# A change to a kernel

A Trainium2 kernel in raw Bass. Each change is traced through the code before it is run; then its result is given, and at the end why.

## The inputs

From the reference program:

~~~python
D_MODEL = 1024
BATCH = 1
SEQ = 512
DEPTH = 1
N_META = 16
D_MIX = D_MODEL
GLA_HEADS = 4
GLA_DK = D_MIX // 4 // GLA_HEADS
GLA_DV = D_MIX // 2 // GLA_HEADS
GLA_RANK = 16
GLA_TAU = 16.0
GLA_CHUNK = 64
GLA_PAD = GLA_CHUNK - N_META
SWA_HEADS = 8
SWA_KV_HEADS = 2
SWA_GROUP = SWA_HEADS // SWA_KV_HEADS
SWA_HD = D_MIX // 2 // SWA_HEADS
SWA_WINDOW = 128
SWA_BLOCK = 128
ROPE_DIM = SWA_HD // 4
ROPE_THETA = 500000.0
D_FF = 4 * D_MODEL
EPS = 1e-5
IN_SIZES = (GLA_HEADS * GLA_DK,
            GLA_HEADS * GLA_DK,
            GLA_HEADS * GLA_DV,
            GLA_HEADS * GLA_DV,
            GLA_RANK,
            SWA_HEADS * SWA_HD,
            SWA_KV_HEADS * SWA_HD,
            SWA_KV_HEADS * SWA_HD)
D_IN = sum(IN_SIZES)
CHUNK = 64
Q_BLOCK = 128
EPS_2 = 1e-6
DA_HEADS = 8
DA_HEAD_DIM = 64
DA_WIDTH = DA_HEADS * 2 * DA_HEAD_DIM
ROPE_THETA_2 = 10000.0
ML_HEADS = 4
ML_WIDTH = D_MODEL
ML_HEAD_DIM = ML_WIDTH // ML_HEADS
CONV_WIDTH = 4
D_FF_2 = 2816
def setup_inputs(seed=0):
    out = dict(first_inputs(seed))
    for name, value in second_inputs(seed + 1).items():
        if name != "x":
            out[name + "_2"] = value
    return out
def setup_inputs(seed=0):
    import zlib
    import numpy as np
    out = dict(_drawn_inputs(seed))
    spreads = {}
    factors = {'norm_mix_w': 2.874,
     'gla_norm_w': 5.855,
     'sinks': 64.0,
     'norm_ff_w': 3.049,
     'lambda_q1_2': 23.524,
     'lambda_k1_2': 64.0,
     'lambda_q2_2': 4.304,
     'lambda_k2_2': 2.802,
     'g_subln_2': 4.623,
     'conv_b_2': 8.0,
     'ml_skip_2': 8.0,
     'g_mlnorm_2': 7.05,
     'g_ff2_2': 3.032}
    for name, (base, spread) in spreads.items():
        noise = np.random.default_rng([zlib.crc32(name.encode()), seed]).standard_normal(out[name].shape)
        drawn = base * np.exp(spread * noise) if base else spread * noise
        out[name] = __import__('jax').numpy.asarray(drawn.astype(out[name].dtype))
    for name, factor in factors.items():
        out[name] = (out[name] * factor).astype(out[name].dtype)
    return out
~~~

## The kernel

This version passes the check below. Parts that the changes do not touch are left out, as marked.

~~~python
from contextlib import ExitStack
import numpy as np
import concourse.bass as bass
from concourse import mybir
F32 = mybir.dt.float32
F32R = mybir.dt.float32r
I32 = mybir.dt.int32
ALU = mybir.AluOpType
ACT = mybir.ActivationFunctionType
AX = mybir.AxisListType
P = 128
T = 512
META = 16
D = 1024
KT = D // P
# ... lines 16 to 24 left out
AH, AHD = 8, 64
# ... lines 26 to 40 left out
IN2 = ([("q", P * j) for j in range(8)] + [("k", D + P * j) for j in range(7)] + [("v", 2 * D + P * j) for j in range(8)]
# ... lines 42 to 57 left out
C_SIDE = C_IN2 + len(IN2)
C_QKV = C_SIDE + len(SIDE)
# ... lines 60 to 83 left out
    after = np.zeros((P, P), np.float32)
# ... lines 85 to 110 left out
def build(nc, t, out):
    ctx = ExitStack()
    with ctx:
# ... lines 114 to 117 left out
        bank = [ctx.enter_context(nc.psum_tensor(f"bank{b}", [P, T], F32)) for b in range(8)]
# ... lines 119 to 166 left out
        chunk_hi, chunk_lo, chunk_done = sem("chunk_hi"), sem("chunk_lo"), sem("chunk_done")
# ... lines 168 to 172 left out
        def s(name):
            if name not in S:
                S[name] = sem(name)
            return S[name]
# ... lines 177 to 185 left out
        def source(c):
# ... lines 187 to 197 left out
            if C_IN2 <= c < C_QKV:
                return [(cols(t["w_in_2"][0], (IN2 + SIDE)[c - C_IN2][1]), (0, P))]
# ... lines 200 to 257 left out
        tabs = sb("tabs", [P, 2, META + T])
# ... lines 259 to 264 left out
        on = [tl(41), tl(42), tl(22), tl(23)]
# ... lines 266 to 311 left out
        A, B, E = tiles(0, 8), tiles(8, 8), tiles(32, 8)
# ... lines 313 to 315 left out
        rot2 = [tiles(24, 4), tiles(28, 4), tiles(24, 4), tiles(34, 4)]
        tabs2 = tabs
# ... lines 318 to 323 left out
        xm_t = [tabs[:, k, 0:T] for k in range(2)]
        outst = [xm_t[side_index(n) % 2] if name == "xm" else tl(40 + n % 2) for n, (name, _) in enumerate(SIDE)]
        after = sb("after", [P, P])
        g32 = tl(42)
        f4, b4 = tabs[0:MH, 0, 0:T], tabs[0:MH, 1, 0:T]
# ... lines 329 to 340 left out
        obuf = [tabs[:, :, 0:T], gg[:, :, 0:T]]
# ... lines 342 to 425 left out
        def _(act):
            link = Link(act, s("act_link"))
            A_ = nc.scalar.activation
            def hi(c, static=None):
                static = c if static is None else static
                if isinstance(c, int):
                    if c >= CHUNKS:
                        return
                    if c >= SPLITS:
                        act.wait_ge(chunk_done, c - SPLITS + 1)
                else:
                    i, per, base = c
                    act.wait_ge(chunk_done, i * per + (base - SPLITS + 1))
# ... lines 439 to 441 left out
            def split_hi(n, kt, src, shift=0.0):
                if n > 0 and kt == (2 if n in BESIDE else 0):
                    act.wait_ge(chunk_done, split_last[n - 1] + 1)
# ... lines 445 to 505 left out
            def place(n):
# ... lines 507 to 509 left out
                for k0 in range(0, P, 2 * w):
                    for par_ in range(2):
                        for cp in range(2):
                            src = bank[4 + 2 * par_ + cp][:, :].rearrange("p (c h i) -> p c h i", c=2, h=2)
                            ins = A_(AT[k0:k0 + w, 2 * cp:2 * cp + 2, par_::2, k0 + w:k0 + 2 * w],
                                     src[k0:k0 + w, :, :, k0 + w:k0 + 2 * w], ACT.Copy)
# ... lines 516 to 566 left out
            def sw_exp(b, heads=range(SH)):
# ... lines 568 to 571 left out
                k0 = P if b == 0 else 0
                for u in heads:
                    link(A_(SW[m][:, u, k0:272], SW[m][:, u, k0:272], ACT.Exp, bias=nm[m][:, u:u + 1], accum_out=rs[m][:, u:u + 1]))
                if SH - 1 in heads:
                    A_(rs[m], rs[m], ACT.Copy).then_inc(s("sw_exp"), 1)
            for c, (name, c0) in enumerate(IN1):
# ... lines 578 to 603 left out
                act.wait_ge(chunk_done, c + 1)
# ... lines 605 to 675 left out
            def ffn1_group(g, chunk, last=False):
                hi(*chunk(0))
                for j in range(2):
                    act.wait_ge(chunk_done, 4 * g + (C_FF1 + j + 1))
# ... lines 680 to 686 left out
            def ffn2_group(g, base, hid0, chunk, before_first=None, in_second=None, last=False):
# ... lines 688 to 690 left out
                for j in range(2):
                    act.wait_ge(chunk_done, 6 * g + (base + 2 * j + 1))
# ... lines 693 to 729 left out
            for i, name in enumerate(("c_cos2", "c_sin2")):
                act.dma_start(tabs[:, i, 0:T], t[name]).then_inc(s("const2"), 16)
            act.dma_start(chunked, t["c_chunked"]).then_inc(s("const2"), 16)
            act.dma_start(after[:, :], t["c_after"]).then_inc(s("const2"), 16)
            def rot_dma(bt):
                src = (A, B)[bt // 2][:, 4 * (bt % 2):4 * (bt % 2) + 4, :]
                act.wait_ge(s("in2_out"), 4 * bt + 4)
                if bt == 2:
                    act.wait_ge(s("rot2_done"), 1)
                for r in (0, 64):
                    for a, b in ((0, 32), (32, 0)):
                        act.dma_start(rot2[bt][r + a:r + a + 32, :, :], src[r + b:r + b + 32, :, :])\
                            .then_inc(s(f"rot2_in{bt % 2}"), 16)
            for n, (name, c0) in enumerate(IN2):
                c, j = C_IN2 + n, c0 // P % 8
                hi(c + AHEAD)
                if n in (4, 8, 12):
                    rot_dma(n // 4 - 1)
                if name in PAIRED and c % 2 == 0:
                    continue
                act.wait_ge(chunk_done, c + 1)
                b = bank[n % 4][:, :]
                if name == "q":
                    ins = A_(A[:, j, :], b, ACT.Copy, scale=AHD ** -0.5)
                elif name == "k":
                    ins = A_(B[:, j, :], b, ACT.Copy)
                else:
                    for x in range(2):
                        ins = A_(C[:, 2 * x:2 * x + 2, (j - 1) * P:(j + 1) * P],
                                 bank[(n - 1 + x) % 4][:, :].rearrange("p (b v) -> p b v", b=2), ACT.Copy)
                        if x == 0:
                            ins.then_inc(s("in2_out"), 1)
                ins.then_inc(s("in2_out"), 1)
            def store_side(n, b):
                if n >= 2:
                    act.wait_ge(s(f"spilled{n % 2}"), 16 * (n // 2))
# ... lines 766 to 773 stand in the diff
            def group_squares(g):
                act.wait_ge(s("av_done"), 4 * (g + 1))
                for q in range(4):
                    ins = A_(oa[g % 2][:, q * P:(q + 1) * P], bank[5][:, q * P:(q + 1) * P], ACT.Square, accum_out=ass_[:, q:q + 1])
                ins.then_inc(s("ass_ready"), 1)
            def group_out(g):
                b, hh = divmod(g, 2)
                act.wait_ge(s("oat_done"), g + 1)
                A_(A[:, 4 * hh:4 * hh + 4, b * P:(b + 1) * P], bank[7][:, :].rearrange("p (h q) -> p h q", h=4), ACT.Copy,
                   scale=sc[:, 63:64]).then_inc(s("ya_out"), 1)
            def mixed_out(i):
                b = i // AH
                act.wait_ge(s("at_t"), i + 1)
                if i >= 2:
                    act.wait_ge(s("av_done"), i - 1)
                A_(amT[i % 2][:, 0:b + 1, :], bank[4][:, 0:(b + 1) * P].rearrange("p (b q) -> p b q", q=P), ACT.Copy).then_inc(s("amt_out"), 1)
            def conv_silu(kt):
                act.wait_ge(s("conv"), kt + 1)
                A_(E[:, kt, :], E[:, kt, :], ACT.Silu).then_inc(s("xc_ready"), 1)
            UNITS = NB * AH
            SILU_AT = {20: range(4), 30: range(4, KT)}
            for i in range(UNITS + 1):
                if i < UNITS:
                    b, h = divmod(i, AH)
                    N = (b + 1) * P
                    act.wait_ge(s("at_nm"), i + 1)
                    for c in range(2):
                        p = 2 * (i % 2) + c
                        ins = A_(ex[i % 2][c][:, 0:N], ex[i % 2][c][:, 0:N], ACT.Exp, bias=anm[:, p:p + 1], accum_out=asum[:, p:p + 1])
                    ins.then_inc(s("at_exp"), 1)
                    hi(C_SIDE + i + AHEAD)
# ... lines 805 to 817 left out
                if i < UNITS:
                    act.wait_ge(chunk_done, C_SIDE + i + 1)
# ... lines 820 to 826 left out
            for m in range(3):
# ... lines 828 to 831 left out
                for pair in range(2):
                    c = C_QKV + 2 * m + pair
                    hi(c + AHEAD)
                    for q in range(4):
                        if q < 3:
                            act.wait_ge(s("qkv_done"), 3 * (c - C_QKV) + q + 1)
                        else:
                            act.wait_ge(chunk_done, c + 1)
                        if c == C_QKV and q == 1:
                            act.wait_ge(s("av_done"), UNITS)
                        A_((Ct, B, Dt)[m][:, 4 * pair + q, :], bank[q][:, :], ACT.Copy).then_inc(s("qkv_out"), 1)
# ... lines 843 to 856 left out
            for i in range(8):
# ... lines 858 to 860 left out
                if second:
                    A_(Dv[b].rearrange("p (i v) -> p i v", i=2)[:, :, MHD:MHD + 1], ones[:, 0:2].unsqueeze(2), ACT.Copy)
                A_(heads, bank[i % 4][:, :].rearrange("p (h v) -> p h v", h=2), ACT.Copy).then_inc(s("vt_out"), 1)
            def pa_evac(n):
                hi(C_PA + n + AHEAD)
                act.wait_ge(chunk_done, C_PA + n + 1)
# ... lines 867 to 910 left out
            for n in range(KT):
                A_(B[:, n, :], B[:, n, :], ACT.Sigmoid)
# ... lines 913 to 941 left out
        def _(pe):
# ... lines 943 to 958 left out
            def project(c, out, static=None, filling=None, between=None):
                static = c if static is None else static
                wait_split(c)
                for kt in range(KT):
                    if filling is not None:
                        wait_high(filling, kt)
                        by_high(out, *w(static, kt), xhi[:, kt, :], kt == 0)
                        wait_low(filling, kt)
                        ins = mm(out, w(static, kt)[0], xlo[:, kt, :], start=False, stop=(kt == KT - 1))
                        continue
                    if between is not None:
                        between(kt)
                    ins = three(out, *w(static, kt), xhi[:, kt, :], xlo[:, kt, :], kt == 0, kt == KT - 1)
                return ins
            def project_two(c, outs, filling, lag, between=None):
                wait_split(c)
                for kt in range(KT + lag):
# ... lines 976 to 982 left out
                    elif kt >= lag:
                        k2 = kt - lag
                        ins = three(outs[1], *w(c + 1, k2), xhi[:, k2, :], xlo[:, k2, :], k2 == 0, k2 == KT - 1)
                        if k2 == KT - 1:
                            ins.then_inc(chunk_done, 1)
                    if kt < KT:
                        wait_low(filling, kt)
                        for n in range(2 if lag == 0 else 1):
                            ins = mm(outs[n], w(c + n, kt)[0], xlo[:, kt, :], start=False, stop=(kt == KT - 1))
                            if kt == KT - 1:
                                ins.then_inc(chunk_done, 1)
                    if between is not None:
                        between(kt)
# ... lines 996 to 1017 left out
            def idle_products(n, b=3):
                for _ in range(n):
                    mm(bank[b][:, 0:2 * P], ones[:, :], ones[:, :].unsqueeze(1).to_broadcast([P, 2, P]), start=True, stop=True)
# ... lines 1021 to 1163 left out
            def sw_score(b, n):
# ... lines 1165 to 1167 left out
                k0, at = P if b == 0 else 0, META + (b - 1) * (META + P)
                mm(out[:, k0:272], q, keys_w[r0:r0 + 64, at + k0:at + 272], start=True, stop=True).then_inc(s("sw_s"), 1)
# ... lines 1170 to 1176 left out
            def sw_turn(b, n):
# ... lines 1178 to 1187 left out
                else:
                    k0 = (0, P + META)[kb]
                    for x in range(4):
                        ins = nc.tensor.transpose(out[:, x * P:(x + 1) * P], SW[b % 2][:, 4 * g + x, k0:k0 + P], ident[:, :])
# ... lines 1192 to 1202 left out
            for c, (name, c0) in enumerate(IN1):
# ... lines 1204 to 1213 left out
                else:
                    pairs = {16: lambda kt: sw_pair(0, kt - 1) if kt % 2 else None,
                             18: lambda kt: first_turn(kt // 2) if kt % 2 and kt // 2 < len(turns(0)) else None}.get(c)
                    ins = project(c, out, between=pairs) if c else project_turning(c, out)
# ... lines 1218 to 1220 left out
                if c not in DONE_LATER:
                    ins.then_inc(chunk_done, 2 if paired or c - 1 in DONE_LATER else 1)
# ... lines 1223 to 1270 left out
            def out1_half(n, part):
# ... lines 1272 to 1281 left out
                if kt == KT - 1:
                    ins.then_inc(chunk_done, 1)
# ... lines 1284 to 1295 left out
            for n in range(4, KT):
                project(C_OUT1 + n, out1_bank(n)[:, :]).then_inc(chunk_done, 1)
            def ffn_group(g, base, per, hb, hid0, first, filling=None, static=None, before_down=None, before_third=None, before_fourth=None):
# ... lines 1299 to 1302 left out
                for j in range(2 if first else 0, n1):
# ... lines 1304 to 1309 left out
                    project(c0 + j, bank[j][:, :], static=st + j).then_inc(chunk_done, 1)
                def down(j, x):
                    ins = three(bank[(4 + x) % 8][:, :], *w(st + n1 + j, x), hidhi[:, j, :], hidlo[:, j, :], j == 0, j == 1)
                    if x == KT - 1:
                        ins.then_inc(chunk_done, 1)
# ... lines 1315 to 1375 left out
            spread(3)
            own_parts()
            ffn_group(0, C_FFA, 6, H_base["FFA"], HID0["FFA"], True, 3, C_FFA,
                      before_down=free_banks, before_third=own_total, before_fourth=lambda: spread(2))
            with pe.Fori(0, (G_FF2 - 1) // 2) as i:
                for m in range(2):
                    ffn_group(i * 2 + (1 + m), C_FFA, 6, H_base["FFA"], HID0["FFA"], False, None, C_FFA + 6 + 6 * m)
            pe.wait_ge(H_added, H_base["OUT2"] - 4)
            ada(24, 40)
            norm(4, [])
            ada_turn(2)
            idle_products(1)
            spread(4)
            ada(40, 72)
            for n, (name, _) in enumerate(IN2):
                c, out = C_IN2 + n, bank[n % 4][:, :]
                if name in PAIRED and c % 2:
                    continue
                if n == 0:
                    project_two(c, [bank[0][:, :], bank[1][:, :]], 4, 0, lambda kt: ada_turn(3) if kt == 5 else None)
                if n < 2:
                    continue
                if n >= 4:
                    pe.wait_ge(s("in2_out"), n - 3 + (name in PAIRED))
                if name in PAIRED:
                    project_pair(c, [bank[n % 4], bank[(n + 1) % 4]]).then_inc(chunk_done, 2)
                else:
                    project(c, out).then_inc(chunk_done, 1)
            UNITS = NB * AH
            def scores(i):
# ... lines 1406 to 1413 stand in the diff
                       start=True, stop=True).then_inc(s("at_s"), 1)
            def turn(i):
                pe.wait_ge(s("am_ready"), i + 1)
                if i:
                    pe.wait_ge(s("amt_out"), i)
                for kb in range(i // AH + 1):
                    ins = nc.tensor.transpose(bank[4][:, kb * P:(kb + 1) * P], am[i % 2][:, kb * P:(kb + 1) * P], ident[:, :])
                ins.then_inc(s("at_t"), 1)
            def av(i):
                b, h = divmod(i, AH)
                pe.wait_ge(s("amt_out"), i + 1)
                if h % 4 == 0 and i:
                    pe.wait_ge(s("oa_out"), i // 4)
                for kb in range(b + 1):
                    ins = mm(bank[5][:, (h % 4) * P:(h % 4 + 1) * P], amT[i % 2][:, kb, :], C[:, kb, h * P:(h + 1) * P],
                             start=(kb == 0), stop=(kb == b))
                ins.then_inc(s("av_done"), 1)
            def group_turn(g):
                pe.wait_ge(s("oa_out"), g + 1)
                if g:
                    pe.wait_ge(s("ya_out"), g)
# ... lines 1435 to 1450 stand in the diff
                else:
                    turn(i - 1)
                g, ph = divmod(i - 5, 4)
                if ph == 0 and 0 <= g < 7:
                    group_turn(g)
                if 1 <= i < UNITS:
                    av(i - 1)
            def gate_logits(m):
                for i in range(8):
                    rows = 32 * (i % 4)
                    ins = mm(bank[7][rows:rows + 8, :], wif[:, 8 * m + i, :], (Ct, B, Dt)[m][:, i, :],
                             start=(m == 0 and i < 4), stop=(m == 2 and i >= 4), skip_group_check=True)
                return ins
            for k in range(6):
                m, pair = divmod(k, 2)
                c = C_QKV + k
                wait_split(c)
                for q in range(4):
                    head, e = 2 * pair + q // 2, q % 2
                    if k:
                        pe.wait_ge(s("qkv_out"), 4 * k + q - 3)
                    for kt in range(2):
                        if k % 4 == 0 or m == 0 or m == 2:
                            pe.wait_ge(x_ready, 8 * (5 if m < 2 else 6) + 2 * head + kt + 1)
                        col = (2 * (q // 2) + kt) * MHD + e * P
                        n = 5 if m < 2 else 6
                        ins = three(bank[q][:, :], whi[:, c % SPLITS, col:col + P], wlo[:, c % SPLITS, col:col + P],
                                    split_high(n, 2 * head + kt), split_low(n, 2 * head + kt), kt == 0, kt == 1)
                    ins.then_inc(chunk_done if q == 3 else s("qkv_done"), 1)
                    if k == 0 and q == 1:
# ... lines 1481 to 1490 left out
            def pa_chunk(n):
                project(C_PA + n, bank[pa_bank[n]][:, :], filling=7 if n == 0 else None).then_inc(chunk_done, 1)
# ... lines 1493 to 1513 left out
            def pb_part(n, part):
# ... lines 1515 to 1523 left out
                if kt == KT - 1:
                    ins.then_inc(chunk_done, 1)
            def head_scores(h):
                for J in range(NB):
# ... lines 1528 to 1537 left out
                    for e in range(2):
                        ins = mm(bank[2 + i % 2][:, 0:N], B[:, 2 * h + e, J * P:(J + 1) * P], Ct[:, 2 * h + e, J * P:T],
# ... lines 1540 to 1575 left out
            for n in range(3, KT):
                if n >= 4:
                    pe.wait_ge(s("merged"), n - 3)
                project(C_PB + n, bank[n % 4][:, :]).then_inc(chunk_done, 1)
            for n in range(KT):
# ... lines 1581 to 1583 left out
                project(C_OUT2 + n, bank[n % 4][:, :], filling=9 if n == 0 else None).then_inc(chunk_done, 1)
# ... lines 1585 to 1616 left out
        def _(dve):
# ... lines 1618 to 1630 left out
            def split_lo(n, kt, src, shift=None):
# ... lines 1632 to 1634 left out
                else:
                    ins = V.scalar_tensor_tensor(out=xlo[:, kt, :], in0=src, scalar=shift, in1=xhi[:, kt, :].bitcast(F32),
                                                 op0=ALU.add, op1=ALU.subtract)
                ins.then_inc(x_ready, 1)
            def rstd_diag(k):
                dve.wait_ge(s("std_ready"), STD_NO[k])
                link(V.reciprocal(rstd4, std4))
                for half in range(2):
                    V.tensor_tensor(diag[:, 2 * half * P:2 * (half + 1) * P].rearrange("p (b q) -> p b q", b=2),
                                    ident[:, :].unsqueeze(1).to_broadcast([P, 2, P]),
                                    rstd4[:, 2 * half:2 * half + 2].unsqueeze(2).to_broadcast([P, 2, P]),
# ... lines 1646 to 1694 left out
            V.tensor_tensor(um[:, :, 0:META], bank[3][:, 0:P].rearrange("p (k t) -> p k t", k=KT),
                            g.unsqueeze(2).to_broadcast([P, KT, META]), ALU.mult).then_inc(s("um_ready"), 1)
# ... lines 1697 to 1709 left out
            link(V.tensor_tensor(msel[:, :], ident[:, 0:META], ident[:, 32:32 + META], ALU.add))
            link(V.tensor_tensor(msel[:, :], msel[:, :], ident[:, 64:64 + META], ALU.add))
            link(V.tensor_tensor(msel[:, :], msel[:, :], ident[:, 96:96 + META], ALU.add))
# ... lines 1713 to 1722 left out
            for j in range(2):
                v = tl(25)[:, 128 * j:128 * j + 128]
                link(V.tensor_tensor_reduce(junk, v[:, 0:64], v[:, 64:128], 1.0, 0.0, ALU.mult, ALU.add, lam[:, j:j + 1]))
            V.tensor_copy(junk[:, 0:1], sc[:, 1:2]).then_inc(s("lam_sums"), 1)
            dve.wait_ge(s("act_once"), ONCE["lam_exp"])
            link(V.tensor_scalar(lam[:, 4:5], lam[:, 2:3], lam[:, 3:4], LAMBDA_INIT, ALU.subtract, ALU.add))
# ... lines 1729 to 1734 left out
            def rotate(x, r, cos, sin):
                link(V.tensor_tensor(x, x, cos, ALU.mult))
                link(V.tensor_tensor(r, r, sin, ALU.mult))
                return V.tensor_tensor(x, x, r, ALU.add)
# ... lines 1739 to 1742 left out
            def diff(lv):
# ... lines 1744 to 1748 left out
                r = first[:, :, :, n - 1:n].to_broadcast([P, 2, T // (2 * n), n])
# ... lines 1750 to 1759 left out
            def head_mask():
                dve.wait_ge(s("ident_loaded"), 32)
                link(V.tensor_reduce(own_head[:, 0:8], ident[:, :].rearrange("p (u k) -> p u k", u=8), AX.X, ALU.add))
                V.tensor_copy(msel8[:, :].rearrange("p (u k) -> p u k", u=SH), msel[:, :].unsqueeze(1).to_broadcast([P, SH, META]))
                link(V.tensor_tensor(own_head[:, 8:12], own_head[:, 0:4], own_head[:, 4:8], ALU.add))
            def gate_sums():
                dve.wait_ge(s("act_once"), ONCE["softplus"])
                for j in range(2):
                    V.tensor_scalar(gg[:, j, META:], bank[5 + j][:, :], pc("b_gate", j), 0.0, ALU.add, ALU.min)
                    link(V.tensor_scalar(gg[:, j, 0:META], bank[7][:, j * META:(j + 1) * META], pc("b_gate", j), 0.0, ALU.add, ALU.min))
                link(V.tensor_tensor(T1, gg[:, :, META:], T1, ALU.subtract))
                link(V.tensor_tensor(e1m, gg[:, :, 0:META], e1m, ALU.subtract))
                for j in range(2):
                    for b in range(NB):
                        V.tensor_tensor_scan(gg[:, j, META + b * P:META + (b + 1) * P], ones[:, :], T1[:, j, b * P:(b + 1) * P],
                                             0.0, ALU.mult, ALU.add)
                    link(V.tensor_tensor_scan(gg[:, j, 0:META], ones[:, 0:META], e1m[:, j, :], 0.0, ALU.mult, ALU.add))
                V.tensor_copy(sc[:, 57:58], sc[:, 1:2]).then_inc(s("g_ready"), 1)
            def select(n):
# ... lines 1779 to 1781 left out
                m = levels[:, n, :].unsqueeze(1).unsqueeze(1).to_broadcast([P, 2, 2, P])
# ... lines 1783 to 1787 left out
            def key_diffs():
                dve.wait_ge(s("ql_ready"), len(LEVELS) - 1)
                last = bx.rearrange("p j (c t) -> p j c t", c=NB)
                V.tensor_tensor(DE[1].rearrange("p j (c t) -> p j c t", c=NB),
                                last[:, :, :, P - 1:P].to_broadcast([P, 2, NB, P]), last, ALU.subtract)
                V.tensor_tensor(e1m, gg[:, :, META - 1:META].to_broadcast([P, 2, META]), gg[:, :, 0:META],
# ... lines 1794 to 1801 left out
            def rope():
                dve.wait_ge(s("rot_in"), 8 * 16)
                link(rotate(skm, skmrot, tabs[:, 0, 0:META], tabs[:, 1, 0:META]))
                rotate(sqk, rot, *(tabs[:, i, META:].unsqueeze(1).to_broadcast([P, 5, T]) for i in range(2)))\
                    .then_inc(s("rope_done"), 1)
            def window_keys():
                dve.wait_ge(s("rope_done"), 1)
                V.tensor_copy(kw[:, :, 0:META], skm.unsqueeze(1).to_broadcast([P, NB, META]))
                V.tensor_copy(kw[:, :, META:], sqk[:, 4, :].rearrange("p (b t) -> p b t", b=NB)).then_inc(s("rope_done"), 1)
            def states():
                dve.wait_ge(s("st_done"), 1)
                for n in range(NB):
                    for j in range(2):
                        for hh in range(2):
# ... lines 1816 to 1820 left out
                            else:
                                ins = V.scalar_tensor_tensor(out=dst, in0=state[r, n - 1, j, c0:c0 + P], scalar=decay[r, j, n - 1:n],
                                                             in1=src, op0=ALU.mult, op1=ALU.add)
                    link(ins)
                V.tensor_copy(sc[:, 59:60], sc[:, 1:2]).then_inc(s("st_ready"), 1)
            def sw_mask(b):
                k0, m = P if b == 0 else 0, b % 2
                if b >= 2:
                    dve.wait_ge(s("sw_pt"), turned[b - 1])
                for n, h in enumerate(HEADS):
                    dve.wait_ge(s("sw_s"), b * SH + n + 1)
                    V.tensor_tensor_reduce(SW[m][:, h, k0:272], score_bank(b, n)[:, k0:272], window[:, k0:], 1.0,
                                           sinks[:, h:h + 1], ALU.add, ALU.max, mx[m][:, h:h + 1]).then_inc(s("sw_sd"), 1)
                dve.wait_ge(s("sw_sd"), SH * (b + 1))
                link(V.tensor_scalar(nm[m], mx[m], -1.0, None, ALU.mult))
                V.tensor_tensor(es[m], sinks[:, :], nm[m], ALU.add).then_inc(s("sw_nm"), 1)
            def sw_normalise(b):
                dve.wait_ge(s("sw_exp"), b + 1)
                rd = rden[b % 2]
                link(V.tensor_tensor(rd, rs[b % 2], es[b % 2], ALU.add))
                link(V.reciprocal(rd, rd))
                V.tensor_tensor(SWM[b % 2].rearrange("p (u k) -> p u k", u=SH), SW[b % 2][:, :, P:P + META],
                                rd.unsqueeze(2).to_broadcast([P, SH, META]), ALU.mult)
                p = SW[b % 2].rearrange("p u (c w) -> p u c w", c=2)[:, :, 1 if b == 0 else 0:, 0:P]
                rd = rd.unsqueeze(2).unsqueeze(3).to_broadcast([P, SH, 1 if b == 0 else 2, P])
# ... lines 1846 to 1898 left out
            def sw_copy(b, n):
                g, kb = turns(b)[n]
                dve.wait_ge(s("sw_pt"), turned[b] + n + 1)
                if kb == 2:
                    ins = V.tensor_tensor(PT[kb].rearrange("p (x q) -> p x q", x=4),
                                          weight_bank(b, n)[:, 0:P].unsqueeze(1).to_broadcast([P, 4, P]),
                                          own_head[:, 8:12].unsqueeze(2).to_broadcast([P, 4, P]), ALU.mult)
# ... lines 1906 to 1908 left out
            def normalise(c):
                V.tensor_tensor(on[c].rearrange("p (h v) -> p h v", h=GH), bank[4 + c][:, :].rearrange("p (h v) -> p h v", h=GH),
                                rsg[:, c * GH:(c + 1) * GH].unsqueeze(2).to_broadcast([P, GH, P]), ALU.mult).then_inc(s("on_ready"), 1)
            dve.wait_ge(s("oss"), 1)
            V.tensor_scalar(ssg, ssg, 1.0 / GDV, EPS1, ALU.mult, ALU.add).then_inc(s("ovar"), 1)
# ... lines 1914 to 1936 left out
            def sum_square(k, kt):
# ... lines 1938 to 1941 left out
                V.tensor_tensor(sq_sum, sq_sum, sq_tile(kt), ALU.add).then_inc(s("sq_summed"), 1)
            for kt in range(4, KT):
                split_lo(1, kt, mixo[kt])
            for c in range(C_OUT1, C_FF1):
# ... lines 1946 to 1952 left out
                dve.wait_ge(chunk_done, c + 1)
                V.tensor_tensor(H[:, n, :], H[:, n, :], out1_bank(n)[:, :], ALU.add).then_inc(H_added, 1)
            def add_quad(g, base, per, quad, gate, then_norm=None):
                for x in range(4 * quad, 4 * quad + 4):
# ... lines 1957 to 1960 left out
                    else:
                        dve.wait_ge(chunk_done, g * per + (base + per))
                    V.scalar_tensor_tensor(out=H[:, x, :], in0=bank[(4 + x) % 8][:, :], scalar=gate(x), in1=H[:, x, :],
                                           op0=ALU.mult, op1=ALU.add).then_inc(H_added, 1)
# ... lines 1965 to 1969 left out
            def ffn_group(g, base, per, gate, chunk, then_norm=None, before_hidden=None, before_adds=None):
# ... lines 1971 to 1974 left out
                for j in range(2):
# ... lines 1976 to 1979 left out
                    else:
                        dve.wait_ge(chunk_done, g * per + (base + 2 * j + 2))
# ... lines 1982 to 2005 left out
            def modulation(n, q0, q1, names):
# ... lines 2007 to 2009 left out
                link(V.tensor_tensor(mods[:, q0:q1].rearrange("p (r g) -> p r g", g=4), turned_,
                                     par[:, a + q0:a + q1].rearrange("p (r g) -> p r g", g=4), ALU.add))
                for n, name in names:
                    m = 3 * n + 1
                    link(V.scalar_tensor_tensor(out=gscale[:, 8 * n:8 * n + 8], in0=mods[:, 8 * m:8 * m + 8], scalar=one_col,
                                                in1=par[:, pcol[name]:pcol[name] + 8], op0=ALU.add, op1=ALU.mult))
# ... lines 2016 to 2020 left out
            def gains():
                modulation(1, 0, 24, [(0, "g_ff1_2")])
                link(V.tensor_tensor(gain23, gscale[:, 0:8], par[:, pcol["final_norm_w"]:pcol["final_norm_w"] + 8], ALU.mult))
                V.tensor_copy(sc[:, 61:62], sc[:, 1:2]).then_inc(s("mods_out"), 1)
            def own_scale():
                dve.wait_ge(s("own_out"), 2)
                for kt in range(KT):
                    ins = V.scalar_tensor_tensor(out=H[:, kt, :], in0=H[:, kt, :], scalar=pc("final_norm_w", kt), in1=own_rstd,
                                                 op0=ALU.mult, op1=ALU.mult)
                link(ins)
                V.tensor_copy(sc[:, 61:62], sc[:, 1:2]).then_inc(s("mods_out"), 1)
            take_sums(1)
            norm(3, before_use=gains)
            lo(C_FFA - 1 + AHEAD)
            ffn_group(0, C_FFA, 6, lambda x: gate_half[:, x:x + 1], lambda j: (C_FFA + j + AHEAD,),
                      before_hidden=lambda: rstd_diag(2), before_adds=own_scale)
            with dve.Fori(0, (G_FF2 - 1) // 2 - 1) as i:
                for m in range(2):
                    b0 = C_FFA + 6 + 6 * m + AHEAD
                    ffn_group(i * 2 + (1 + m), C_FFA, 6, lambda x: gate_half[:, x:x + 1], lambda j: ((i, 12, b0 + j), b0 + j))
            for g in range(G_FF2 - 2, G_FF2):
                ffn_group(g, C_FFA, 6, lambda x: gate_half[:, x:x + 1], lambda j: ffn_chunk(C_FFA + 6 * g + j + AHEAD),
                          4 if g == G_FF2 - 1 else None)
            take_sums(3)
            norm(4, before_use=lambda: modulation(2, 24, 40, [(1, "g_mix_2")]), in_loop=lambda: take_sums(4))
            lo(C_IN2 - 1 + AHEAD)
            modulation(3, 40, 72, [(2, "g_ff2_2")])
            V.tensor_copy(sc[:, 61:62], sc[:, 1:2]).then_inc(s("mods_out"), 1)
            link(V.tensor_scalar(sc[:, 63:64], pc("g_subln_2"), 1.0 - LAMBDA_INIT, None, ALU.mult))
            def rotate2(bt):
                x = (A, B)[bt // 2][:, 4 * (bt % 2):4 * (bt % 2) + 4, :]
# ... lines 2052 to 2063 stand in the diff
                V.tensor_tensor(oa[g % 2].rearrange("p (h v) -> p h v", h=4), bank[5][:, :].rearrange("p (h v) -> p h v", h=4),
                                ars[:, 0:4].unsqueeze(2).to_broadcast([P, 4, P]), ALU.mult).then_inc(s("oa_out"), 1)
            def conv(n, d):
# ... lines 2067 to 2074 stand in the diff
                    ins = V.scalar_tensor_tensor(out=E[:, n, d:], in0=x[:, 0:T - d], scalar=w, in1=E[:, n, d:],
                                                 op0=ALU.mult, op1=ALU.add)
                    if d < CONV - 1:
                        link(ins)
                    else:
                        ins.then_inc(s("conv"), 1)
            for i in range(UNITS + 1):
                if i < UNITS:
                    b, h = divmod(i, AH)
                    N = (b + 1) * P
                    p = 2 * (i % 2)
                    for c in range(2):
                        dve.wait_ge(s("at_s"), 2 * i + c + 1)
                        V.tensor_tensor_reduce(ex[i % 2][c][:, 0:N], bank[2 * c + i % 2][:, 0:N], chunked[:, T - N:], 1.0, NEG,
                                               ALU.add, ALU.max, amx[:, p + c:p + c + 1]).then_inc(s("at_sd"), 1)
                    dve.wait_ge(s("at_sd"), 2 * i + 2)
                    V.tensor_scalar(anm[:, p:p + 2], amx[:, p:p + 2], -1.0, None, ALU.mult).then_inc(s("at_nm"), 1)
                    lo(C_SIDE + i + AHEAD)
                if i < UNITS:
                    dve.wait_ge(s("at_exp"), i + 1)
                    link(V.reciprocal(ar[:, p:p + 2], asum[:, p:p + 2]))
                    link(V.tensor_tensor(ar[:, p + 1:p + 2], ar[:, p + 1:p + 2], lam[:, 5:6], ALU.mult))
                    e0, e1 = (x[:, 0:N] for x in ex[i % 2])
                    link(V.tensor_scalar(e1, e1, ar[:, p + 1:p + 2], None, ALU.mult))
                    if i >= 2:
                        dve.wait_ge(s("at_t"), i - 1)
                    V.scalar_tensor_tensor(out=am[i % 2][:, 0:N], in0=e0, scalar=ar[:, p:p + 1], in1=e1,
                                           op0=ALU.mult, op1=ALU.add).then_inc(s("am_ready"), 1)
# ... lines 2103 to 2108 stand in the diff
                for k, at in enumerate(XM_AT):
                    for d in ((0, 1), (2,), (3,))[i - at - 1] if at < i <= at + 3 else ():
                        conv(k, d)
            for kt in range(2, KT):
                split_lo(5, kt, E[:, kt, :])
            for k in range(6):
                if k == 1:
                    group_normalise(7)
                if k == 4:
                    for kt in range(KT):
                        split_lo(6, kt, Dt[:, kt, :])
                lo(C_QKV + k + AHEAD)
            for kt in range(KT):
                split_lo(7, kt, A[:, kt, :])
                if kt == 1:
                    dve.wait_ge(s("gates_done"), 1)
                    V.tensor_copy(g32, bank[7][:, :]).then_inc(s("gate_rows"), 1)
            for J, x in enumerate(R4):
                V.tensor_copy(x[:, 0:P], after[:, :])
                if J < NB - 1:
                    V.tensor_scalar(x[:, P:].rearrange("k (b p) -> k b p", p=P), ident[:, :].unsqueeze(1).to_broadcast([P, NB - 1 - J, P]),
                                    0.0, None, ALU.mult)
            dve.wait_ge(s("act_once"), ONCE["f_softplus"])
            link(V.scalar_tensor_tensor(out=l4, in0=f4, scalar=0.0, in1=l4, op0=ALU.min, op1=ALU.subtract))
            for b in range(NB):
                ins = V.tensor_tensor_scan(b4[:, b * P:(b + 1) * P], ones[0:MH, :], l4[:, b * P:(b + 1) * P], 0.0, ALU.mult, ALU.add)
            link(ins)
            dve.wait_ge(s("f4_in"), 2)
            link(V.tensor_tensor(c4, c4, b4, ALU.subtract))
            V.tensor_copy(lst, b4[:, P - 1::P])
            V.tensor_reduce(cmx, c4.rearrange("h (b t) -> h b t", b=NB), AX.X, ALU.max)
            link(V.memset(carry[:, 0:1], 0.0))
            for I in range(NB - 1):
                link(V.tensor_scalar(carry[:, I + 1:I + 2], carry[:, I:I + 1], cmx[:, I:I + 1], lst[:, I:I + 1], ALU.max, ALU.add))
# ... lines 2143 to 2150 left out
            for J in range(NB):
                d = [0.0, lst[:, J:J + 1]]
                for I in range(J + 2, NB):
                    d.append(Gd[:, 4 * J + I:4 * J + I + 1])
                    link(V.tensor_tensor(d[-1], d[-2], lst[:, I - 1:I], ALU.add))
# ... lines 2156 to 2178 left out
            for h in range(MH):
# ... lines 2180 to 2191 left out
                V.tensor_scalar(ssm[:, 0:4], ssm[:, 0:4], 1.0 / MHD, EPS2, ALU.mult, ALU.add).then_inc(s("avar"), 1)
# ... lines 2193 to 2207 left out
                for e in range(2):
                    y = E[:, 2 * h + e, :]
                    link(V.scalar_tensor_tensor(out=y, in0=bank[4 + e][:, :], scalar=pc("g_mlnorm_2", 2 * h + e), in1=y,
                                                op0=ALU.mult, op1=ALU.add))
# ... lines 2212 to 2219 left out
            for n in range(KT):
# ... lines 2221 to 2224 left out
                V.tensor_tensor(Dt[:, n, :], Dt[:, n, :], B[:, n, :], ALU.mult)
                dve.wait_ge(chunk_done, C_PB + n + 1)
                link(V.tensor_tensor(A[:, n, :], bank[n % 4][:, :], Ct[:, n, :], ALU.mult))
                V.tensor_tensor(A[:, n, :], A[:, n, :], Dt[:, n, :], ALU.add).then_inc(s("merged"), 1)
# ... lines 2229 to 2231 left out
            for n in range(KT):
# ... lines 2233 to 2237 left out
                dve.wait_ge(chunk_done, C_OUT2 + n + 1)
                V.scalar_tensor_tensor(out=H[:, n, :], in0=bank[n % 4][:, :], scalar=mods[:, 40 + n:41 + n], in1=H[:, n, :],
                                       op0=ALU.mult, op1=ALU.add).then_inc(H_added, 1)
# ... lines 2241 to 2256 left out
        def _(pool):
            G = nc.gpsimd
# ... lines 2259 to 2272 left out
            pool.dma_start(sinks[:, :], t["sinks"].to_broadcast([P, SH])).then_inc(s("const_loaded"), 16)
            for at in range(2):
                pool.dma_start(b_if[32 * at:32 * at + MH, :], t["b_if_2"][:, MH * at:MH * at + MH].rearrange("a g -> g a")).then_inc(s("const_loaded"), 16)
            for b in range(NB):
                pool.wait_ge(s(f"x_loaded{b}"), 16)
            pool.dma_start(tl(22, 2).bitcast(I32).rearrange("p (l i) -> p l i", l=8), t["c_levels"]).then_inc(s("const_loaded"), 16)
            pool.dma_start(window, t["c_window"]).then_inc(s("const_loaded"), 16)
            pool.dma_start(tabs[:, 0, :], t["c_cos1"]).then_inc(s("const_loaded"), 16)
            pool.dma_start(tabs[:, 1, :], t["c_sin1"]).then_inc(s("const_loaded"), 16)
            for j, name in enumerate(("lambda_q1_2", "lambda_k1_2", "lambda_q2_2", "lambda_k2_2")):
                pool.dma_start(tl(25)[:, 64 * j:64 * j + 64], t[name].to_broadcast([P, 64])).then_inc(s("const_loaded"), 16)
            pool.wait_ge(s("act_once"), ONCE["silu_c"])
            pool.wait_ge(x_ready, 24)
            ring = [s(f"ada_in{i}") for i in range(3)]
            total = 9 * KT
            def load(n):
                m, kt = divmod(n, KT)
                pool.dma_start(st_ada[n % 3], t["w_ada_2"][0, kt * P:(kt + 1) * P, m * D:(m + 1) * D]).then_inc(ring[n % 3], 16)
            load(0)
            load(1)
            for n in range(total):
                m, kt = divmod(n, KT)
                if n == 6 * KT:
                    pool.wait_ge(s("mods_out"), 2)
                if n + 2 < total:
                    load(n + 2)
                pool.wait_ge(ring[n % 3], 16 * (n // 3 + 1))
                acc = acc_ada[:, m * D:(m + 1) * D]
                dst = acc if kt == 0 else t_ada
                link(G.tensor_scalar(dst, st_ada[n % 3], silu_c[:, kt:kt + 1], 0.0, ALU.mult, ALU.add))
                if kt:
                    G.tensor_tensor(acc, acc, t_ada, ALU.add).then_inc(s("ada_sum"), 1)
# ... lines 2305 to 2335 stand in the diff
                pool.wait_ge(s(f"spilled{q}"), 8 * len(SIDE))
            pool.wait_ge(s("av_done"), NB * AH)
            pool.dma_start(Dt, spill["xm"].rearrange("k p t -> p k t")).then_inc(s("xm_in"), 16)
            group_rstd(7)
            def store_pa(n):
                pool.wait_ge(s("pa_out"), n + 1)
                pool.dma_start(spill["pa"][n], pa_st).then_inc(s("pa_spilled"), 16)
            def load_o(h):
                if h >= 2:
                    pool.wait_ge(s("yb_ready"), h - 1)
                pool.dma_start(obuf[h % 2], spill["op"][2 * h:2 * h + 2].rearrange("k p t -> p k t")).then_inc(s(f"o_in{h % 2}"), 16)
            for n in pa_of[0]:
                store_pa(n)
            pool.wait_ge(s("cT_ready"), 1)
            pool.wait_ge(s("R_ready"), NB)
            load_o(0)
            load_o(1)
            for h in range(MH):
                if h == MH - 1:
                    pool.wait_ge(s("kq_done"), MH * NB)
                    for dst, name in ((B, "ga"), (Ct, "gb")):
                        pool.dma_start(dst, spill[name].rearrange("k p t -> p k t")).then_inc(s("gates_in"), 16)
                for n in pa_of[h + 1]:
                    store_pa(n)
                if h + 2 < MH:
                    load_o(h + 2)
            pool.wait_ge(s("pa_spilled"), 16 * KT)
            pool.wait_ge(s("hnT_done"), MH)
            pool.dma_start(Dt, spill["pa"].rearrange("k p t -> p k t")).then_inc(s("pa_in"), 16)
_INS = ['x', 'meta_tokens', 'norm_mix_w', 'w_in', 'w_gate_up', 'b_gate', 'gla_norm_w', 'sinks', 'w_out', 'norm_ff_w',
        'w_ff1', 'w_ff2', 'final_norm_w', 'c_2', 'w_ada_2', 'b_ada_2', 'g_ff1_2', 'w1_gate_2', 'w1_up_2', 'w1_down_2',
# ... lines 2367 to 2383 left out
~~~

## The check

Each version is built for the chip and then run in the instruction-level simulator with its race detector on. The run must end, and the outputs must be finite and agree with the reference within bounds. A version can fail by a data race, a semaphore race, a deadlock, NaN or inf, wrong values, a read of memory that it has not written, or a refusal by the build. The simulator fills memory that was never written with NaN and refuses most reads of bytes that still belong to an earlier tile.

## Change 1, to the kernel above

~~~diff
--- before.py
+++ after.py
@@ -766,8 +766,7 @@
                 if n in XM_AT:
                     k = XM_AT.index(n)
                     if k < 2:
-                        act.wait_ge(s("rot2_done"), 3)
-                        act.wait_ge(s("key_turned"), 4)
+                        act.wait_ge(s("rot2_done"), 5)
                     else:
                         act.wait_ge(s("conv"), k - 1)
                 A_(outst[n], b, ACT.Copy).then_inc(s("side_out"), 1)
@@ -1406,8 +1405,8 @@
                 b, h = divmod(i, AH)
                 if i >= 2:
                     pe.wait_ge(s("at_sd"), 2 * (i - 1))
-                if 4 <= i < AH:
-                    pe.wait_ge(s("key_turned"), i - 3)
+                if i == AH - 1:
+                    pe.wait_ge(s("rot2_done"), 5)
                 for c in range(2):
                     r = slice(64 * c, 64 * c + 64)
                     mm(bank[2 * c + i % 2][:, 0:(b + 1) * P], A[r, h, b * P:(b + 1) * P], B[r, h, 0:(b + 1) * P],
@@ -1435,16 +1434,18 @@
                 for q in range(4):
                     ins = nc.tensor.transpose(bank[7][:, q * P:(q + 1) * P], oa[g % 2][:, q * P:(q + 1) * P], ident[:, :])
                 ins.then_inc(s("oat_done"), 1)
-            pe.wait_ge(s("in2_out"), len(IN2))
-            pe.wait_ge(s("rot2_done"), 3)
+            def first_scores(kt):
+                if kt == 2:
+                    pe.wait_ge(s("in2_out"), len(IN2))
+                    pe.wait_ge(s("rot2_done"), 4)
+                    scores(0)
+                    scores(1)
             pe.wait_ge(s("mods_out"), 3)
-            scores(0)
-            scores(1)
             for i in range(UNITS + 1):
                 if i < UNITS:
                     if i:
                         pe.wait_ge(s("side_out"), i)
-                    project(C_SIDE + i, bank[6][:, :], between=(lambda kt: turn(i - 1) if kt == KT // 2 else None) if i else None).then_inc(chunk_done, 1)
+                    project(C_SIDE + i, bank[6][:, :], between=(lambda kt: turn(i - 1) if kt == KT // 2 else None) if i else first_scores).then_inc(chunk_done, 1)
                     if i % 2 and i + 1 < UNITS:
                         scores(i + 1)
                         scores(i + 2)
@@ -2052,12 +2053,18 @@
                 r = rot2[bt]
                 dve.wait_ge(s(f"rot2_in{bt % 2}"), 64 * (bt // 2 + 1))
                 rotate(x, r, *(tabs[:, i, 0:T].unsqueeze(1).to_broadcast([P, 4, T]) for i in range(2))).then_inc(s("rot2_done"), 1)
+            def rotate2_keys(k0, k1):
+                dve.wait_ge(s("rot2_in3" if k0 == 4 else "rot2_in4"), 64)
+                rotate(B[:, k0:k1, :], rot2[3][:, k0 - 4:k1 - 4, :],
+                       *(tabs[:, i, 0:T].unsqueeze(1).to_broadcast([P, k1 - k0, T]) for i in range(2))).then_inc(s("rot2_done"), 1)
             for n in range(len(IN2)):
                 lo(C_IN2 + n + AHEAD)
                 if n in (6, 10, 14):
                     if n == 6:
                         dve.wait_ge(s("const2"), 64)
                     rotate2(n // 4 - 1)
+                if n == 20:
+                    rotate2_keys(4, 7)
             UNITS = NB * AH
             def group_normalise(g):
                 dve.wait_ge(s("group_rstd"), g + 1)
@@ -2067,8 +2074,6 @@
                 x = xm_t[n % 2]
                 w = pc("conv_w_2", 8 * (CONV - 1 - d) + n)
                 if d == 0:
-                    if n == 2:
-                        dve.wait_ge(s("key_turned"), 4)
                     dve.wait_ge(s("side_out"), XM_AT[n] + 1)
                     link(V.tensor_scalar(E[:, n, :], x, w, pc("conv_b_2", n), ALU.mult, ALU.add))
                 else:
@@ -2103,6 +2108,8 @@
                 if i == UNITS - 1:
                     for kt in range(2):
                         split_lo(5, kt, E[:, kt, :])
+                if i == 2:
+                    rotate2_keys(7, 8)
                 g, ph = divmod(i - 5, 4)
                 if ph == 0 and 0 <= g < 7:
                     group_normalise(g)
@@ -2305,31 +2312,21 @@
                     pool.wait_ge(s("ada_sum"), (KT - 1) * m + kt)
                     if kt == KT - 1:
                         G.tensor_copy(sc[:, 62:63], sc[:, 1:2]).then_inc(s("ada_acc"), 1)
-            pool.wait_ge(s("in2_out"), len(IN2))
-            for r in (0, 64):
-                for a, b in ((0, 32), (32, 0)):
-                    pool.dma_start(rot2[3][r + a:r + a + 32, :, :], B[r + b:r + b + 32, 4:8, :]).then_inc(s("rot2_in3"), 16)
-            def rotate_key(h):
-                x, r = B[:, h, :], rot2[3][:, h - 4, :]
-                if h == 4:
-                    pool.wait_ge(s("rot2_in3"), 64)
-                    pool.wait_ge(s("const2"), 64)
-                link(G.tensor_tensor(x, x, tabs[:, 0, 0:T], ALU.mult))
-                link(G.tensor_tensor(r, r, tabs[:, 1, 0:T], ALU.mult))
-                G.tensor_tensor(x, x, r, ALU.add).then_inc(s("key_turned"), 1)
+            for done, k0, k1 in ((15, 4, 7), (len(IN2), 7, 8)):
+                pool.wait_ge(s("in2_out"), done)
+                for r in (0, 64):
+                    for a, b in ((0, 32), (32, 0)):
+                        pool.dma_start(rot2[3][r + a:r + a + 32, k0 - 4:k1 - 4, :], B[r + b:r + b + 32, k0:k1, :])\
+                            .then_inc(s("rot2_in3" if k0 == 4 else "rot2_in4"), 16)
             def group_rstd(g):
                 pool.wait_ge(s("ass_ready"), g + 1)
                 link(G.tensor_scalar(ass_[:, 4:8], ass_[:, 0:4], 1.0 / P, EPS2, ALU.mult, ALU.add))
                 G.tensor_tensor(ars[:, 0:4], ass_[:, 4:8], ars[:, 4:8], ALU.pow).then_inc(s("group_rstd"), 1)
-            pool.wait_ge(s("in2_out"), 1)
             link(G.memset(ars[:, 4:8], -0.5))
-            rotate_key(4)
             for n, (name, _) in enumerate(SIDE):
                 g, ph = divmod(n - 5, 4)
                 if ph == 0 and 0 <= g < 7:
                     group_rstd(g)
-                if 1 <= n <= 3:
-                    rotate_key(4 + n)
                 pool.wait_ge(s("side_out"), n + 1)
                 pool.dma_start(spill[name][side_index(n)], outst[n]).then_inc(s(f"spilled{n % 2}"), 16)
             for q in range(2):
~~~

### Trace

1. The hunks, in order.
   - ACT `store_side`: the first two xm stores (into `tabs`) wait `rot2_done` 5 instead of `rot2_done` 3 plus `key_turned` 4.
   - PE `scores`: the per-head `key_turned` waits become one wait, `rot2_done` 5 at i = 7.
   - PE: units 0 and 1 move into the first side projection, at kt 2, behind `in2_out` len(IN2) and `rot2_done` 4. Only `mods_out` 3 still precedes bank 6.
   - DVE: `rotate2_keys(4, 7)` at n = 20 of the IN2 loop, touching B, `rot2[3]` and `tabs`.
   - DVE `conv`: the `key_turned` wait is removed.
   - DVE: `rotate2_keys(7, 8)` at i = 2.
   - Pool: the key DMAs split in two (`rot2_in3`, new `rot2_in4`); the GpSimd rotations and the `in2_out` 1 wait go.

2. Key counts. Printed IN2 begins with 8 q (n 0..7), 7 k (n 8..14, j 0..6) and 8 v (n 15..22). The tail is left out; the old DMA read `B[..., 4:8, :]` after len(IN2), so key 7 has to follow, giving 24. ACT increments `in2_out` once per q and k, so 15 means B tiles 0..6 are written. The v pairs increment twice each, reaching 23, and key 7 gives 24. Pool waits of 15 and 24 cover B[4:7] and B[7:8] exactly. Only ACT increments this semaphore.

3. Does DVE see complete swapped halves? Each Pool pass issues four DMAs of 16, totalling 64. `rotate2_keys` waits 64 on `rot2_in3` or `rot2_in4`, chosen by the same k0 == 4 test on both engines. The Trainium skill's DMA page says that the full increment means the data has landed. Separate semaphores also prevent the second batch from filling the first count. The DMA's source read is finished before DVE overwrites B in place.

4. Operands of the rotation. `B[:, 4:7, :]`, `rot2[3][:, 0:3, :]` and the table broadcast are all [P, 3, T]; for key 7 they are [P, 1, T]. All start at partition 0, so no pair starts in different quadrants. `rotate` links each product before the sum. `const2` 64 was waited at n = 6 on this engine and covers cos2 and sin2.

5. Can the earlier DMA strike live data in tiles 34..36? E is tiles 32..39, so `rot2[3]` is E[2..5]. Conv has not begun. The ada storage map is left out, but `ada(40, 72)` is issued by PE before IN2, and `ada_turn(3)` sits inside chunk 0. DVE's `modulation(3, ...)` precedes its IN2 loop. `in2_out` 15 lies behind those PE operations and the splits. No printed consumer of tiles 34..36 remains in n 15..23.

6. Does the n = 20 wait on DVE close a cycle? DVE has already issued `lo` through C_IN2 + 20 + AHEAD. Pool needs only `in2_out` 15, hence chunk 14, whose low split is earlier. Pool's ada sums must finish before PE's `ada(40, 72)`. ACT's `in2_out` 15 does not need this rotation. No cycle.

7. `rot2_done` values. The old rotations give 1, 2, 3 at n = 6, 10, 14; keys 4..6 give 4; key 7 gives 5. All come from DVE in order. PE's wait of 4 makes heads 0..6 readable. Scores run in pairs: 0 and 1 in project 0, 2 and 3 after i = 1, 4 and 5 after 3, 6 and 7 after 5. Unit 7 is the first to read B[7], and it waits 5. Unit 15 comes later on PE.

8. Is 5 reachable? DVE's i = 2 needs `at_exp` 3, scores(2) and the DMA behind `in2_out` 24. Scores(2) waits `at_sd` 2, given at DVE i = 0. None needs scores(7). PE therefore waits at unit 7 only for work from earlier units.

9. Could ACT block before it supplies `at_exp` 3? `store_side(n)` waits 5 only at XM_AT[0] and XM_AT[1]. ACT issues exp(i) before `store_side(i)`, so XM_AT[0] of 0 or 1 would hang. XM_AT is left out, but the old code fixes a bound. Pool issued `rotate_key(7)` at n = 3, after waiting `side_out` 3 at n = 2. A store at n ≤ 2 waiting `key_turned` 4 would have hung the passing version, so XM_AT[0] is at least 3. At store 3, ACT has already given `at_exp` 3, and DVE can finish its i = 2 work.

10. Trace of `first_scores`. For i = 0 the conditional passes the function itself; for later i it passes the turn lambda. `project` calls it before kt 2's products. Unit 0 writes banks 0 and 2, unit 1 banks 1 and 3. These were IN2 output banks, and `in2_out` 24 proves that ACT evacuated them. Bank 6's accumulation is in another bank, so the zero region of the scores' first matmuls does not touch it.

11. Bank 6 now starts before `in2_out` 24. IN2 uses only banks 0..3. Earlier ada and norm users precede the split and `mods_out` 3, which comes after modulation. FFN adds to H finished before the norm. The removed order guarded nothing printed in bank 6.

12. Does a stall at kt 2 starve ACT's last IN2 turn? That turn needs chunk 23, completed before the side project, and its `hi` may wait for an earlier `chunk_done`. The old PE order also held all of side chunk 0 until `in2_out` 24, so ACT cannot need side chunk 0 there. DVE's rotation to 4 is also independent of it.

13. Overwrites after rotation. The `tabs` stores wait 5, so all five rotations have read it. Conv(2) writes E[2], tile 34, on DVE after at least i = 4; the reads at n = 20 are on the same engine with many linked operations between. E[5], tile 37, is written by conv(5), later than i = 2. The removed `key_turned` wait protected against GpSimd, which no longer touches those tiles.

14. Pool remainder. `memset` of `ars[:, 4:8]` stays linked before `group_rstd`. The removed `in2_out` 1 is implied by the 24 wait. Its spills begin after the key 7 DMA issue and are not required for `in2_out`.

15. The riskiest new access is unit 7 reading B[7] and the ACT overwrite of `tabs` around the same time; both are closed by `rot2_done` 5. The hang suspicion is closed by the old `side_out` ordering. The remaining doubt is the hidden tile and bank map. The forecast is a pass.

Verdict before the run: it passes the check (chance of passing: 88 in 100).

### Result

The version passed the check. It also gave the right result on a Trainium2 chip.

## Why change 1 passed

A near version failed with a semaphore race:

~~~text
SemaphoreRace: Pool (I-12884) increments semaphore 245:rot2_in3 from 64 to 80 and is not ordered after DVE (I-10947)'s wait for it >= 64, which can be met by Pool (I-12879) (incremented it to 16), Pool (I-12880) (incremented it to 32), Pool (I-12881) (incremented it to 48), Pool (I-12882) (incremented it to 64) and also by Pool (I-12880) (incremented it to 32), Pool (I-12881) (incremented it to 48), Pool (I-12882) (incremented it to 64) and this update: on hardware the wait may pass after either.
~~~

From that version to this one:

~~~diff
--- before.py
+++ after.py
@@ -2055,5 +2055,5 @@
                 rotate(x, r, *(tabs[:, i, 0:T].unsqueeze(1).to_broadcast([P, 4, T]) for i in range(2))).then_inc(s("rot2_done"), 1)
             def rotate2_keys(k0, k1):
-                dve.wait_ge(s("rot2_in3"), 64 if k0 == 4 else 128)
+                dve.wait_ge(s("rot2_in3" if k0 == 4 else "rot2_in4"), 64)
                 rotate(B[:, k0:k1, :], rot2[3][:, k0 - 4:k1 - 4, :],
                        *(tabs[:, i, 0:T].unsqueeze(1).to_broadcast([P, k1 - k0, T]) for i in range(2))).then_inc(s("rot2_done"), 1)
@@ -2318,5 +2318,5 @@
                     for a, b in ((0, 32), (32, 0)):
                         pool.dma_start(rot2[3][r + a:r + a + 32, k0 - 4:k1 - 4, :], B[r + b:r + b + 32, k0:k1, :])\
-                            .then_inc(s("rot2_in3"), 16)
+                            .then_inc(s("rot2_in3" if k0 == 4 else "rot2_in4"), 16)
             def group_rstd(g):
                 pool.wait_ge(s("ass_ready"), g + 1)
~~~

The change makes Pool issue two batches of four DMAs. Each DMA adds 16, and the second batch waits only for `pool.wait_ge(s("in2_out"), done)` with `done` at len(IN2). Nothing orders that batch after DVE's wait for the first.

The near version counted both on `rot2_in3`, waiting 64 and then 128. Its message names I-12884 raising the count from 64 to 80 and not ordered after the DVE wait of I-10947. The increments of I-12880, I-12881, I-12882 and I-12884 also make 64, without I-12879. DVE could then rotate keys 4 to 6 before one swapped block had landed.

The passing lines choose `"rot2_in3" if k0 == 4 else "rot2_in4"` on both engines, so each wait of 64 needs all four DMAs of its own batch. The deciding rule comes from the message. The Trainium skill's DMA page agrees: DMAs in flight that share a semaphore can fill each other's count. The near version on a chip: not run.

The older `rot2_in0`, shared by `bt` 0 and 2, is protected by `if bt == 2: act.wait_ge(s("rot2_done"), 1)`.

The trace in hindsight. The forecast was right. Step 3 decided it: four DMAs of 16 make 64, and separate semaphores keep the second batch out of the first count. Recounted: `in2_out` is 15 after the q and k tiles, 23 after four v pairs and 24 after key 7; `rot2_done` runs 1, 2, 3, 4, 5; unit 7 is the first to read `B[7]`.

Step 2 inferred the left-out tail of `IN2`. Step 9 bounded the left-out `XM_AT` at 3 or more through the old `rotate_key` order. Steps 5, 6 and 11 rested on left-out ada, norm and tile lines. The simulator pass settles those doubts for the simulator; the chip run shows only a right result.

To carry over. When one group of DMAs is split into two batches that a consumer awaits separately, check that the second batch is either issued only after the consumer's first wait or after the first batch's increments, or counted on a semaphore of its own.
